# A change to a kernel

A Trainium2 kernel in Tile. Each change is traced through the code before it is run; then its result is given, and at the end why.

## The inputs

From the reference program:

~~~python
D_MODEL = 1024
BATCH = 1
SEQ = 1024
DEPTH = 1
ATT_HEADS = 16
ATT_KV_HEADS = 4
ATT_GROUP = ATT_HEADS // ATT_KV_HEADS
ATT_HEAD_DIM = 64
WINDOW = 128
DN_HEADS = 8
DN_HEAD_DIM = 128
CONV_K = 4
CHUNK = 64
D_FF = 4 * D_MODEL
ATT_Q_W = ATT_HEADS * ATT_HEAD_DIM
ATT_KV_W = ATT_KV_HEADS * ATT_HEAD_DIM
DN_W = DN_HEADS * DN_HEAD_DIM
IN_SPLITS = (ATT_Q_W, ATT_KV_W, ATT_KV_W, DN_W, DN_W, DN_W, DN_W, DN_HEADS, DN_HEADS, D_MODEL, D_MODEL)
D_IN = ATT_Q_W + 2 * ATT_KV_W + 4 * DN_W + 2 * DN_HEADS + 2 * D_MODEL
ALPHA = (2 * DEPTH) ** 0.25
BETA_INIT = (8 * DEPTH) ** -0.25
LN_EPS = 1e-5
RMS_EPS = 1e-6
ADA_SCALE = 0.2
kernel_name = "hybrid_swa_sink_gdn_parallel_deepnorm_adaln"
_drawn_inputs = setup_inputs
def setup_inputs(seed: int = 0) -> dict:
    key = jax.random.key(seed)
    ks = jax.random.split(key, 24)
    nrm = jax.random.normal
    L, D = DEPTH, D_MODEL
    dt = jnp.exp(jax.random.uniform(ks[8], (L, DN_HEADS), minval=np.log(1e-3), maxval=np.log(1e-1)))
    return {
        "x": nrm(ks[0], (BATCH, SEQ, D), jnp.float32),
        "c": nrm(ks[1], (BATCH, D), jnp.float32),
        "w_ada": nrm(ks[2], (L, D, 6 * D), jnp.float32) * (ADA_SCALE * D ** -0.5),
        "b_ada": nrm(ks[3], (L, 6 * D), jnp.float32) * 0.01,
        "w_in": nrm(ks[4], (L, D, D_IN), jnp.float32) * D ** -0.5,
        "conv_w": nrm(ks[5], (L, CONV_K, 3 * DN_W), jnp.float32) * CONV_K ** -0.5,
        "a_log": jnp.log(jax.random.uniform(ks[6], (L, DN_HEADS), minval=1.0, maxval=16.0)),
        "dt_bias": dt + jnp.log(-jnp.expm1(-dt)),
        "sinks": nrm(ks[7], (L, ATT_HEADS), jnp.float32),
        "dn_norm_w": 1.0 + 0.02 * nrm(ks[9], (L, DN_HEAD_DIM), jnp.float32),
        "w_oa": nrm(ks[10], (L, ATT_Q_W, D), jnp.float32) * ATT_Q_W ** -0.5,
        "w_ob": nrm(ks[11], (L, DN_W, D), jnp.float32) * DN_W ** -0.5,
        "w_out": nrm(ks[12], (L, D, D), jnp.float32) * (BETA_INIT * D ** -0.5),
        "ln1_g": 1.0 + 0.02 * nrm(ks[13], (L, D), jnp.float32),
        "ln1_b": 0.02 * nrm(ks[14], (L, D), jnp.float32),
        "w_ff1": nrm(ks[15], (L, D, D_FF), jnp.float32) * D ** -0.5,
        "b_ff1": 0.02 * nrm(ks[16], (L, D_FF), jnp.float32),
        "w_ff2": nrm(ks[17], (L, D_FF, D), jnp.float32) * (BETA_INIT * D_FF ** -0.5),
        "b_ff2": 0.02 * nrm(ks[18], (L, D), jnp.float32),
        "ln2_g": 1.0 + 0.02 * nrm(ks[19], (L, D), jnp.float32),
        "ln2_b": 0.02 * nrm(ks[20], (L, D), jnp.float32),
    }
def setup_inputs(seed=0):
    import zlib
    import numpy as np
    out = dict(_drawn_inputs(seed))
    spreads = {}
    factors = {'b_ada': 4.918,
     'sinks': 200.0,
     'dn_norm_w': 24.949,
     'ln1_b': 2.77,
     'b_ff1': 4.669,
     'b_ff2': 4.067,
     'ln2_g': 22.849,
     'ln2_b': 23.695,
     'w_oa': 4.531,
     'ln1_g': 2.677}
    for name, (base, spread) in spreads.items():
        noise = np.random.default_rng([zlib.crc32(name.encode()), seed]).standard_normal(out[name].shape)
        drawn = base * np.exp(spread * noise) if base else spread * noise
        out[name] = __import__('jax').numpy.asarray(drawn.astype(out[name].dtype))
    for name, factor in factors.items():
        out[name] = (out[name] * factor).astype(out[name].dtype)
    return out
~~~

## The kernel

This version passes the check below. Parts that the changes do not touch are left out, as marked.

~~~python
import heapq
from contextlib import ExitStack
import concourse.bass as bass
import concourse.tile as tile
from concourse import mybir
from concourse._compat import with_exitstack
from concourse.masks import make_identity
F32 = mybir.dt.float32
F32R = mybir.dt.float32r
BF16 = mybir.dt.bfloat16
AF = mybir.ActivationFunctionType
ALU = mybir.AluOpType
# ... lines 13 to 15 left out
P = 128
D = 1024
S = 1024
KT = D // P
NT = S // P
HALF = 512
# ... lines 22 to 29 left out
def hybrid_layer_kernel(ctx: ExitStack, tc: tile.TileContext,
# ... lines 31 to 35 left out
    w_ada, b_ada, w_in, conv_w = w_ada[0], b_ada[0], w_in[0], conv_w[0]
# ... lines 37 to 40 left out
    V, A, G, T = nc.vector, nc.scalar, nc.gpsimd, nc.tensor
    const = ctx.enter_context(tc.tile_pool(name="const", bufs=1))
    wp = ctx.enter_context(tc.tile_pool(name="wp", bufs=4))
    big = ctx.enter_context(tc.tile_pool(name="big", bufs=1))
    ps = ctx.enter_context(tc.tile_pool(name="ps", bufs=2, space=PSUM))
    dram = ctx.enter_context(tc.tile_pool(name="dram", bufs=1, space=DRAM))
    def psum(tag, bufs, name=None):
# ... lines 48 to 52 left out
    attn_d = dram.tile([KT, P, S], F32, name="attn_d")
# ... lines 54 to 56 left out
    og_d = dram.tile([KT, P, S], F32, name="og_d")
    kt_d = dram.tile([8, P, S], F32, name="kt_d")
    kd_d = dram.tile([8, P, S], F32, name="kd_d")
    e_d = dram.tile([8, P, S], F32, name="e_d")
    re_d = dram.tile([8, P, S], F32, name="re_d")
# ... lines 62 to 78 left out
    amask = const.tile([P, 2 * P], F32, name="amask")
# ... lines 80 to 90 left out
    c_col = const.tile([P, KT], F32, name="c_col")
    nc.sync.dma_start(out=c_col, in_=c.rearrange("(k p) -> p k", p=P))
    rows_a = wp.tile([P, P], F32, tag="wl", name="rows_a")
    rows_b = wp.tile([P, P], F32, tag="wl", name="rows_b")
# ... lines 95 to 97 left out
    for src, n in ((b_ada, 48), (ln1_g, KT), (ln1_b, KT), (b_ff1, D_FF // P), (dn_norm_w, 1)):
# ... lines 99 to 103 left out
    for dst, src in ((cols, rows_a), (convc, rows_b)):
        t = psum("a", 2)
        T.transpose(t[:, 0:P], src, ident)
        V.tensor_copy(out=dst, in_=t[:, 0:P])
    bada, g1c, b1c = cols[:, 0:48], cols[:, 48:56], cols[:, 56:64]
    bf1, normw = cols[:, 64:96], cols[:, 96:97]
    convw = convc[:, 0:96].rearrange("p (j k) -> p j k", j=4)
    sinkc = const.tile([P, 16], F32, name="sinkc")
    nc.gpsimd.dma_start(out=sinkc, in_=sinks[None, :].partition_broadcast(P))
    dtb = const.tile([P, 8], F32, name="dtb")
    nc.gpsimd.dma_start(out=dtb, in_=dt_bias[None, :].partition_broadcast(P))
    alog = const.tile([P, 8], F32, name="alog")
    nc.gpsimd.dma_start(out=alog, in_=a_log[None, :].partition_broadcast(P))
    A.activation(out=c_col, in_=c_col, func=AF.Silu)
# ... lines 118 to 134 stand in the diff
    CH, NL = 2, 6
    NF = D_FF // P
# ... lines 137 to 150 stand in the diff
        wseq += [in_cols(w_in, col + h * P) for col in (C_DQ, C_DV, C_Z)]
    wseq += [in_cols(w_oa, f * P) for f in range(KT)] + [in_cols(w_ob, f * P) for f in range(KT)]
    for q in range(4):
        for kh in range(2):
            wseq.append((w_out[kh * 512:(kh + 1) * 512, q * Q:(q + 1) * Q].rearrange("(k p) c -> p k c", p=P),
                         [P, 4, Q], None))
    def ff2_rows(f, spare=None):
        return (w_ff2[f * P:(f + 1) * P, :], [P, D], spare)
    wseq += [in_cols(w_ff1, f * P) for f in range(CH)]
    for i in range(NC):
        n = CH if i < NC - 1 else 4
        wseq += [in_cols(w_ff1, (CH * (i + 1) + f) * P) for f in range(n)]
# ... lines 163 to 175 stand in the diff
        res = []
        for half in range(2):
            sl = slice(half * HALF, (half + 1) * HALF)
            t = mm_tile()
            for k in range(KT):
                T.matmul(t, lhsT=wh[:, k, :], rhs=xh[k][:, sl], start=k == 0, stop=False)
                T.matmul(t, lhsT=wh[:, k, :], rhs=xl[k][:, sl], start=False, stop=False)
                T.matmul(t, lhsT=wl[:, k, :], rhs=xh[k][:, sl], start=False, stop=k == KT - 1)
            res.append(t)
        return res
    halves = [slice(0, HALF), slice(HALF, 2 * HALF)]
    events, count, order = [], [0], [0]
# ... lines 188 to 220 stand in the diff
            t = wp.tile([P, 4, n], F32, tag=tag, name="adaw")
            nc.sync.dma_start(out=t, in_=w_ada[kh * 512:(kh + 1) * 512, lo:lo + n].rearrange("(k p) c -> p k c", p=P))
            ts.append(t)
        m = n // P
        if rows:
# ... lines 226 to 228 left out
            acc = pool.tile([1, n], F32, tag="adarow", name="adarow", bufs=2)
            A.activation(out=acc, in_=t[0:1, 0:n], func=AF.Copy)
        else:
            acc = pool.tile([P, n], F32, tag="adaacc", name="adaacc", bufs=2)
# ... lines 233 to 243 left out
        V.tensor_tensor(out=dst, in0=t[:, 0:m], in1=bada[:, lo // P:lo // P + m], op=ALU.add)
# ... lines 245 to 252 left out
    gp_pool = tc.tile_pool(name="gp", bufs=2, side="right")
    gpool = gp_pool.__enter__()
    vhl_pool = tc.tile_pool(name="vhl", bufs=1, side="right")
# ... lines 256 to 262 left out
    with tc.tile_pool(name="p0", bufs=1, side="right") as p0:
# ... lines 264 to 308 left out
    beta, g, negegc, ekd, last = (small(n) for n in ("beta", "g", "negegc", "ekd", "last"))
    irk, rk, nbrk2, brk, kdc = (small(n) for n in ("irk", "rk", "nbrk2", "brk", "kdc"))
# ... lines 311 to 313 left out
    with tc.tile_pool(name="pa", bufs=2, side="right") as pa:
# ... lines 315 to 376 left out
                re = pa.tile([P, S], F32, tag="re", name="re", bufs=1)
                e = pa.tile([P, S], F32, tag="e", name="e")
                dl = pa.tile([P, NT, P], F32, tag="dl", name="dl", bufs=1)
# ... lines 380 to 396 left out
            pad = pool.tile([P, S + 4], F32, tag="pad", name="pad", bufs=bufs)
# ... lines 398 to 405 left out
        for h in range(8):
            kT = pa.tile([P, S], F32, tag="kT", name="kT")
# ... lines 408 to 410 left out
            junk = pa.tile([P, P], F32, tag="junk", name="junk")
            tps = []
            for half in range(2):
                tp = psum("b", 2)
                for j in range(4):
                    n = 4 * half + j
                    T.transpose(tp[:, j * P:(j + 1) * P], kT[:, n * P:(n + 1) * P], ident)
                    A.activation(out=junk, in_=tp[:, j * P:(j + 1) * P], func=AF.Square,
                                 accum_out=ssk[:, n, h:h + 1])
# ... lines 420 to 426 left out
            kd = pa.tile([P, S], F32, tag="kd", name="kd", bufs=1)
# ... lines 428 to 441 left out
                                           scalar=nbrk2[:, n, h:h + 1], in1=e[:, n * P:(n + 1) * P],
                                           op0=ALU.mult, op1=ALU.mult)
            for b in range(2):
                r = slice(64 * b, 64 * b + 64)
# ... lines 446 to 455 stand in the diff
    pb = pb_pool.__enter__()
    M = so.tile([P, 64, 64], F32, name="M")
    Mf = M.rearrange("p s c -> p (s c)")
# ... lines 459 to 461 left out
    def solve_step(s):
        w = 63 - s
        t = so.tile([P, 1024], F32, tag="st", name="stt", bufs=1)
        tv = t[:, 0:s * w].rearrange("p (a b) -> p a b", a=s)
        V.tensor_tensor(out=tv, in0=bc(M[:, 0:s, s:s + 1], [P, s, w]),
                        in1=bc(M[:, s:s + 1, s + 1:64], [P, s, w]), op=ALU.mult)
        V.tensor_tensor(out=M[:, 0:s, s + 1:64], in0=M[:, 0:s, s + 1:64], in1=tv, op=ALU.add)
    def solve_store():
        nc.gpsimd.dma_start(out=tt_d.rearrange("h b n s c -> (h b n) (s c)"), in_=Mf)
    def solve_store_t(q):
        t = so.tile([P, 16, 64], F32, tag="st", name="tc", bufs=1)
# ... lines 473 to 479 stand in the diff
    for s in range(1, 63):
        at(SOL0 + (SOL1 - SOL0) * acc_c // sum(cost), solve_step, s)
# ... lines 482 to 498 stand in the diff
        hh = pb.tile([P, S], F32R, tag=f"khh{i}", name="khh", bufs=1)
# ... lines 500 to 509 stand in the diff
        qss[j] = qs
        def done(half, pt):
            sl = halves[half]
            for i in range(2):
                r = slice(64 * i, 64 * i + 64)
                o = slice(64 - 64 * i, 128 - 64 * i)
                A.activation(out=qs[i][r, sl], in_=pt[r], func=AF.Copy, scale=0.125)
                V.scalar_tensor_tensor(out=qs[i][o, sl], in0=pt[r], scalar=0.125,
                                       in1=qs[i][r, sl].bitcast(F32), op0=ALU.mult, op1=ALU.subtract)
        return done
    def gate_done(i):
        t = gpool.tile([P, S], F32, tag="gate", name="gate")
        def done(half, pt):
            A.activation(out=t[:, halves[half]], in_=pt, func=AF.Copy)
            if half == 1:
                nc.sync.dma_start(out=(ga_d if i < KT else gb_d)[i % KT], in_=t)
        return done
    att = {}
    def att_scores(s):
        j, n = s // 8, s % 8
        hh, ll = kks[j // 2]
        qs = qss[j]
        lo = max(n - 1, 0) * P
        W = (n + 1) * P - lo
        mo = 2 * P - W
        sc = psum("a", 2)
        sm = pb.tile([P, 2, 2 * P], F32, tag="sm", name="sm")
        st = pb.tile([P, 12], F32, tag="stat", name="stat")
        for i in range(2):
# ... lines 539 to 558 stand in the diff
        tp = psum("b", 2)
        for b in range(nb):
            for i in range(2):
                T.transpose(tp[:, (2 * b + i) * P:(2 * b + i + 1) * P], sm[:, i, b * P:(b + 1) * P], ident)
# ... lines 563 to 569 stand in the diff
        ph, pl_, nb = att.pop(s)
        av = psum("c", 1)
        for b in range(nb):
            vt = vhl[:, max(n - 1, 0) + b, j // 2, :]
# ... lines 574 to 620 stand in the diff
        return slice(n * P, (n + 1) * P)
# ... lines 622 to 628 stand in the diff
        dl = nc.gpsimd.dma_start
        for i in range(2):
            r = slice(64 * i, 64 * i + 64)
            dl(out=L21[r], in_=l21_d[h, :, i::2, :])
# ... lines 633 to 645 stand in the diff
        Z = d["Z"] = big4("Z", shape=[P, 4, 64], bufs=1)
        zp = psum("b", 2)
        for n in range(NT):
# ... lines 649 to 655 stand in the diff
        xp = psum("b", 2)
        for n in range(NT):
            r, o = slice(64 * (n % 2), 64 * (n % 2) + 64), slice(64 - 64 * (n % 2), 128 - 64 * (n % 2))
# ... lines 659 to 788 stand in the diff
        heads[h]["vT"] = pce.tile([P, S], F32, tag="vT", name="vT")
# ... lines 790 to 814 stand in the diff
        if sec in (2, 5):
            b = p2.tile([1, HALF], F32, tag="adab", name="adab", bufs=1)
            nc.gpsimd.dma_start(out=b, in_=b_ada[None, lo:lo + HALF])
            T.matmul(t[0:1, :], lhsT=ones[:, 0:1], rhs=acc, start=True, stop=True)
            V.scalar_tensor_tensor(out=b, in0=t[0:1, :], scalar=1.0, in1=b, op0=ALU.add, op1=ALU.add)
            nc.gpsimd.dma_start(out=gt_d[f // 2:f // 2 + 1, halves[half]], in_=b)
        else:
            dst = (sh2 if sec == 3 else sc2)[:, 4 * half:4 * half + 4]
            for j in range(4):
                T.matmul(t[:, j:j + 1], lhsT=acc[:, j * P:(j + 1) * P], rhs=ones[:, 0:1], start=True, stop=True)
            V.tensor_tensor(out=dst, in0=t[:, 0:4], in1=bada[:, lo // P:lo // P + 4], op=ALU.add)
            if sec == 4:
                V.tensor_scalar(out=dst, in0=dst, scalar1=1.0, scalar2=None, op0=ALU.add)
        if f == 7:
            V.tensor_tensor(out=b1c, in0=b1c, in1=sc2, op=ALU.mult)
            V.tensor_tensor(out=sh2, in0=b1c, in1=sh2, op=ALU.add)
            V.tensor_tensor(out=sc2, in0=g1c, in1=sc2, op=ALU.mult)
# ... lines 832 to 866 stand in the diff
    mh, ml = [None] * KT, [None] * KT
# ... lines 868 to 875 stand in the diff
        def done(half, pt):
            sl = halves[half]
            V.tensor_tensor(out=sg[:, sl], in0=pt, in1=sg[:, sl], op=ALU.mult)
            V.tensor_tensor(out=sg[:, sl], in0=sg[:, sl], in1=ta[:, sl], op=ALU.add)
            split(mh[f][:, sl], ml[f][:, sl], sg[:, sl])
# ... lines 881 to 890 stand in the diff
            V.bn_stats(out=st[:, 6 * half:6 * half + 6], in_=r[:, halves[half]])
        V.bn_aggr(out=st[:, 12:14], in_=st[:, 0:12])
        A.activation(out=st[:, 14:15], in_=st[:, 13:14], func=AF.Sqrt, bias=eps_ln)
        V.reciprocal(out=st[:, 15:16], in_=st[:, 14:15])
    def row(dst, src):
        nc.gpsimd.dma_start(out=dst, in_=src[None, :].partition_broadcast(P))
    u2h = [big2.tile([P, S], F32R, tag=f"h{k}", name=f"u2h{k}") for k in range(KT)]
    u2l = [big2.tile([P, S], F32R, tag=f"l{k}", name=f"u2l{k}") for k in range(KT)]
    with tc.tile_pool(name="pe", bufs=2, side="right") as pe:
# ... lines 900 to 902 left out
        for q in range(4):
            qs_ = slice(q * Q, (q + 1) * Q)
            wt = next_w(2)
            for t in range(NT):
# ... lines 907 to 910 left out
                for k in range(KT):
                    wh, wl = wt[k // 4]
# ... lines 913 to 927 left out
                st = pe.tile([P, 16], F32, tag="st", name="st")
# ... lines 929 to 952 left out
    with tc.tile_pool(name="pf", bufs=2, side="right") as pf:
        acc = [big.tile([P, D], F32, tag=f"h{t}", name="acc") for t in range(NT)]
        def ff1(f):
            pst = fm_unit(u2h, u2l)
            hh = pf.tile([P, S], F32R, tag="hh", name="hh", bufs=6)
            hl = big.tile([P, S], F32R, tag=f"l{f % 6}", name="hl")
# ... lines 959 to 966 left out
        def ff2(fs, hs, first=False, last=False):
# ... lines 968 to 992 left out
                    st = pf.tile([P, 16], F32, tag="st", name="st")
# ... lines 994 to 1006 left out
        V.tensor_tensor(out=G2, in0=G2, in1=B2, op=ALU.mult)
        row(B2, ln1_b)
        V.scalar_tensor_tensor(out=B2, in0=B2, scalar=ALPHA, in1=G2, op0=ALU.mult, op1=ALU.add)
        row(G2, ln1_g)
        V.tensor_scalar(out=G2, in0=G2, scalar1=ALPHA, scalar2=None, op0=ALU.mult)
        def residual(t):
            r = pf.tile([P, D], F32, tag="hh", name="rr", bufs=6)
# ... lines 1014 to 1038 left out
        fs = list(range(NF - NL, NF))
        ff2(fs, [hs[f] for f in fs], last=True)
# ... lines 1041 to 1050 left out
    arrays, args = {}, []
# ... lines 1052 to 1055 left out
    for i, (shape, dtype) in enumerate(_OUTS):
# ... lines 1057 to 1063 left out
~~~

## The check

Each version is built for the chip and then run in the instruction-level simulator with its race detector on. The run must end, and the outputs must be finite and agree with the reference within bounds. A version can fail by a data race, a semaphore race, a deadlock, NaN or inf, wrong values, a read of memory that it has not written, or a refusal by the build. The simulator fills memory that was never written with NaN and refuses most reads of bytes that still belong to an earlier tile. Tile gives a tile its slot at its first write; tiles of one tag take their slots in the order in which the code first writes them, while other ready work may be reordered; a deadlock over slots is found when the kernel is built.

## Change 1, to the kernel above

~~~diff
--- before.py
+++ after.py
@@ -118,17 +118,15 @@
     def split(hi, lo, src):
         A.activation(out=hi, in_=src, func=AF.Copy)
         V.tensor_tensor(out=lo, in0=src, in1=hi.bitcast(F32), op=ALU.subtract)
-    def load_split(src, shape, spare):
+    def load_raw(src, shape, spare):
         raw = wp.tile(shape, F32, tag="wr", name="wr", bufs=2)
         nc.sync.dma_start(out=raw, in_=src)
+        return raw, shape, spare
+    def parts_of(raw, shape, spare):
         if spare is None:
-            hi = wp.tile(shape, F32R, tag="wh", name="wh")
-            lo = wp.tile(shape, F32R, tag="wl", name="wl")
-        else:
-            hi = big2.tile(shape, F32R, tag=f"h{spare}", name="swh")
-            lo = big2.tile(shape, F32R, tag=f"l{spare}", name="swl")
-        split(hi, lo, raw)
-        return hi, lo
+            return wp.tile(shape, F32R, tag="wh", name="wh"), wp.tile(shape, F32R, tag="wl", name="wl")
+        return (big2.tile(shape, F32R, tag=f"h{spare}", name="swh"),
+                big2.tile(shape, F32R, tag=f"l{spare}", name="swl"))
     def in_cols(w, col):
         return (w[:, col:col + P].rearrange("(k p) c -> p k c", p=P), [P, KT, P], None)
     Q = 256
@@ -137,14 +135,17 @@
     NC = (NF - NL) // CH
     wseq = [in_cols(w_in, C_DK + h * P) for h in range(8)]
     gates = [C_GA + f * P for f in range(KT)] + [C_GB + f * P for f in range(KT)]
-    units_b = [("g", 0), ("g", 1), ("k", 0), ("q", 0)]
-    gi_ = 2
-    for j in range(8):
-        grp = ([("k", 1)] if j == 2 else []) + ([("q", j + 1)] if j < 7 else [])
-        while len(grp) < (3 if j < 7 else 1):
-            grp.append(("g", gi_))
+    units_b, gi_, qi_, ki_ = [], 0, 0, 0
+    for kind in "kqggqggqggqkqggqggqggqgggg":
+        if kind == "g":
+            units_b.append((kind, gi_))
             gi_ += 1
-        units_b += grp
+        elif kind == "q":
+            units_b.append((kind, qi_))
+            qi_ += 1
+        else:
+            units_b.append((kind, ki_))
+            ki_ += 1
     for kind, i in units_b:
         wseq.append(in_cols(w_in, gates[i] if kind == "g" else (C_KA if kind == "k" else C_QA) + i * P))
     for h in range(8):
@@ -163,13 +164,18 @@
         wseq += [ff2_rows(CH * i + f) for f in range(CH)]
     wseq += [in_cols(w_ff1, f * P) for f in range(NF - 2, NF)]
     wseq += [ff2_rows(NF - NL + f, None if f < 4 else f) for f in range(NL)]
-    ready = []
+    ready, raws = [], []
     AHEAD = 2
     def next_w(n=1):
-        while len(ready) < n + AHEAD and wseq:
-            if wseq[0][2] is not None and len(ready) >= n:
-                break
-            ready.append(load_split(*wseq.pop(0)))
+        while len(ready) < n + AHEAD and (raws or wseq):
+            if not raws:
+                if wseq[0][2] is not None and len(ready) >= n:
+                    break
+                raws.append(load_raw(*wseq.pop(0)))
+            r = raws.pop(0)
+            hi, lo = parts_of(*r)
+            split(hi, lo, r[0])
+            ready.append((hi, lo))
         return [ready.pop(0) for _ in range(n)]
     def fm_unit(xh, xl):
         wh, wl = next_w()[0]
@@ -188,33 +194,56 @@
     def at(p, f, *args):
         order[0] += 1
         heapq.heappush(events, (p, order[0], f, args))
+    def after(n, f, *args):
+        at(count[0] + n, f, *args)
     def run_events(p):
         while events and events[0][0] <= p:
             _, _, f, args = heapq.heappop(events)
             f(*args)
+    def drain_events():
+        while events:
+            count[0] = max(count[0], events[0][0])
+            run_events(count[0])
+    def stream_w():
+        while len(raws) < 2 and wseq:
+            raws.append(load_raw(*wseq.pop(0)))
+        hi, lo = ready.pop(0)
+        def part(hl, raw, p):
+            split(hl[0][:, p], hl[1][:, p], raw[:, p])
+        def start():
+            if raws:
+                r = raws.pop(0)
+                hl = parts_of(*r)
+                ready.append(hl)
+                m = r[1][1] // 2
+                for i in range(2):
+                    after(16 * i, part, hl, r[0], slice(m * i, m * i + m))
+        after(16, start)
+        return hi, lo
     def stream_unit(xh, xl, done, interleave=False):
-        wh, wl = next_w()[0]
+        wh, wl = stream_w()
         ts = [None, None]
         def step(half, k):
             sl = halves[half]
             if k == 0:
                 ts[half] = mm_tile()
-            for w, xx in ((wh, xh), (wh, xl), (wl, xh)):
+            for m in range(3):
+                w, xx = ((wh, xh), (wh, xl), (wl, xh))[m]
                 run_events(count[0])
-                T.matmul(ts[half], lhsT=w[:, k, :], rhs=xx[k][:, sl], start=k == 0 and xx is xh and w is wh,
-                         stop=k == KT - 1 and w is wl)
+                T.matmul(ts[half], lhsT=w[:, k, :], rhs=xx[k][:, sl], start=k == 0 and m == 0,
+                         stop=k == KT - 1 and m == 2)
                 count[0] += 1
         if interleave:
             for k in range(KT):
                 for half in range(2):
                     step(half, k)
             for half in range(2):
-                done(half, ts[half])
+                after(1, done, half, ts[half])
         else:
             for half in range(2):
                 for k in range(KT):
                     step(half, k)
-                done(half, ts[half])
+                after(1, done, half, ts[half])
     def ada_cols(pool, dst, lo, n, tag, plus, rows):
         ts = []
         for kh in range(2):
@@ -446,10 +475,10 @@
                 nc.gpsimd.dma_start(out=md_d[h, b].rearrange("n s c -> s n c"), in_=mt[r, :, r])
             nc.gpsimd.dma_start(out=l21_d[h], in_=mt[0:64, :, 64:128])
     pv_pool.__exit__(None, None, None)
-    manual = tc.manual_schedule(engines={mybir.EngineType.PE})
+    manual = tc.manual_schedule(engines={mybir.EngineType.PE, mybir.EngineType.DVE, mybir.EngineType.Activation})
     manual.__enter__()
     Q0 = 48 * len(units_b)
-    SLOT0, SLOT, LAG = 220, 17, 24
+    SLOT0, SLOT, TURN, VAL = 128, 17, 21, 33
     psol_pool = tc.tile_pool(name="psol", bufs=1)
     so = psol_pool.__enter__()
     pb_pool = tc.tile_pool(name="pb", bufs=2, side="right")
@@ -473,7 +502,7 @@
         V.tensor_copy(out=t, in_=M[:, :, 16 * q:16 * q + 16].rearrange("p s c -> p c s"))
         nc.gpsimd.dma_start(out=t_d.rearrange("h b n c s -> (h b n) (c s)")[:, q * 1024:(q + 1) * 1024],
                             in_=t.rearrange("p c s -> p (c s)"))
-    SOL0, SOL1 = 90, 1180
+    SOL0, SOL1 = 60, 1130
     cost = [s * (63 - s) + 80 for s in range(1, 63)]
     at(SOL0, solve_init)
     acc_c = 0
@@ -482,17 +511,13 @@
         acc_c += cost[s - 1]
     at(SOL1, solve_store)
     for q in range(4):
-        at(SOL1 + 5 * q, solve_store_t, q)
-    at(SOL1 + 40, lambda: psol_pool.__exit__(None, None, None))
+        at(SOL1 + 6 + 8 * q, solve_store_t, q)
     kks, qss, kraw = {}, {}, {}
     def k_done(u):
         t = pb.tile([P, S], F32, tag="ks", name="ks", bufs=1)
         kraw[u] = t
         def done(half, pt):
             A.activation(out=t[:, halves[half]], in_=pt, func=AF.Copy)
-            if u == 0 and half == 1:
-                k_parts(0, 0)
-                k_parts(0, 1)
         return done
     def k_parts(u, i):
         t = kraw[u]
@@ -500,10 +525,13 @@
         ll = pb.tile([P, S], F32R, tag=f"kll{i}", name="kll", bufs=1)
         r = slice(64 * i, 64 * i + 64)
         o = slice(64 - 64 * i, 128 - 64 * i)
-        A.activation(out=hh[r], in_=t[r], func=AF.Copy)
-        A.activation(out=hh[o], in_=t[r], func=AF.Copy)
-        V.tensor_tensor(out=ll[r], in0=t[r], in1=hh[r].bitcast(F32), op=ALU.subtract)
-        V.tensor_copy(out=ll[o], in_=ll[r].bitcast(F32))
+        def part(sl):
+            A.activation(out=hh[r, sl], in_=t[r, sl], func=AF.Copy)
+            V.tensor_tensor(out=ll[r, sl], in0=t[r, sl], in1=hh[r, sl].bitcast(F32), op=ALU.subtract)
+            A.activation(out=hh[o, sl], in_=t[r, sl], func=AF.Copy)
+            V.tensor_copy(out=ll[o, sl], in_=ll[r, sl].bitcast(F32))
+        for half in range(2):
+            after(7 * half, part, halves[half])
         kks[2 * u + i] = (hh, ll)
     def q_done(j):
         qs = [pb.tile([P, S], F32R, tag=f"qs{i}", name="qs") for i in range(2)]
@@ -539,20 +567,29 @@
             o = sc[:, i * 2 * P:i * 2 * P + W]
             T.matmul(o, lhsT=qs[i][:, n * P:(n + 1) * P], rhs=hh[:, lo:lo + W], start=True, stop=False)
             T.matmul(o, lhsT=qs[i][:, n * P:(n + 1) * P], rhs=ll[:, lo:lo + W], start=False, stop=True)
-        for i in range(2):
-            V.tensor_tensor_reduce(out=sm[:, i, 0:W], in0=sc[:, i * 2 * P:i * 2 * P + W], in1=amask[:, mo:mo + W],
-                                   scale=1.0, scalar=sinkc[:, 2 * j + i:2 * j + i + 1], op0=ALU.add, op1=ALU.max,
-                                   accum_out=st[:, i:i + 1])
-        V.tensor_scalar(out=st[:, 2:4], in0=st[:, 0:2], scalar1=-1.0, scalar2=None, op0=ALU.mult)
-        V.tensor_tensor(out=st[:, 4:6], in0=sinkc[:, 2 * j:2 * j + 2], in1=st[:, 0:2], op=ALU.subtract)
-        for i in range(2):
-            A.activation(out=sm[:, i, 0:W], in_=sm[:, i, 0:W], func=AF.Exp, bias=st[:, 2 + i:3 + i],
-                         accum_out=st[:, 6 + i:7 + i])
-        A.activation(out=st[:, 4:6], in_=st[:, 4:6], func=AF.Exp)
-        V.tensor_tensor(out=st[:, 8:10], in0=st[:, 6:8], in1=st[:, 4:6], op=ALU.add)
-        V.reciprocal(out=st[:, 10:12], in_=st[:, 8:10])
-        for i in range(2):
-            A.activation(out=sm[:, i, 0:W], in_=sm[:, i, 0:W], func=AF.Copy, scale=st[:, 10 + i:11 + i])
+        def top():
+            for i in range(2):
+                V.tensor_tensor_reduce(out=sm[:, i, 0:W], in0=sc[:, i * 2 * P:i * 2 * P + W],
+                                       in1=amask[:, mo:mo + W], scale=1.0,
+                                       scalar=sinkc[:, 2 * j + i:2 * j + i + 1], op0=ALU.add, op1=ALU.max,
+                                       accum_out=st[:, i:i + 1])
+            V.tensor_scalar(out=st[:, 2:4], in0=st[:, 0:2], scalar1=-1.0, scalar2=None, op0=ALU.mult)
+            V.tensor_tensor(out=st[:, 4:6], in0=sinkc[:, 2 * j:2 * j + 2], in1=st[:, 0:2], op=ALU.subtract)
+        def expo():
+            for i in range(2):
+                A.activation(out=sm[:, i, 0:W], in_=sm[:, i, 0:W], func=AF.Exp, bias=st[:, 2 + i:3 + i],
+                             accum_out=st[:, 6 + i:7 + i])
+            A.activation(out=st[:, 4:6], in_=st[:, 4:6], func=AF.Exp)
+        def inv():
+            V.tensor_tensor(out=st[:, 8:10], in0=st[:, 6:8], in1=st[:, 4:6], op=ALU.add)
+            V.reciprocal(out=st[:, 10:12], in_=st[:, 8:10])
+        def scale():
+            for i in range(2):
+                A.activation(out=sm[:, i, 0:W], in_=sm[:, i, 0:W], func=AF.Copy, scale=st[:, 10 + i:11 + i])
+        after(2, top)
+        after(6, expo)
+        after(11, inv)
+        after(12, scale)
         att[s] = sm, W // P
     def att_turn(s):
         sm, nb = att.pop(s)
@@ -563,7 +600,12 @@
         F = nb * 2 * P
         ph = pb.tile([P, HALF], F32R, tag="ph", name="ph")
         pl_ = pb.tile([P, HALF], F32R, tag="pl", name="pl")
-        split(ph[:, 0:F], pl_[:, 0:F], tp[:, 0:F])
+        def parts():
+            A.activation(out=ph[:, 0:F], in_=tp[:, 0:F], func=AF.Copy)
+            after(2, low)
+        def low():
+            V.tensor_tensor(out=pl_[:, 0:F], in0=tp[:, 0:F], in1=ph[:, 0:F].bitcast(F32), op=ALU.subtract)
+        after(2, parts)
         att[s] = ph, pl_, nb
     def att_values(s):
         j, n = s // 8, s % 8
@@ -574,47 +616,60 @@
             T.matmul(av[:, 0:256], lhsT=vt, rhs=ph[:, b * 256:(b + 1) * 256], start=b == 0, stop=False)
             T.matmul(av[:, 0:256], lhsT=vt, rhs=pl_[:, b * 256:(b + 1) * 256], start=False, stop=b == nb - 1)
         bot = pb.tile([64, 256], F32, tag="bot", name="bot")
-        A.activation(out=bot, in_=av[64:128, 0:256], func=AF.Copy)
-        if n % 2 == 0:
-            att["at"] = pb.tile([P, 2 * P], F32, tag="at", name="at")
-        o = att["at"]
-        for i in range(2):
-            V.tensor_tensor(out=o[64 * i:64 * i + 64, (n % 2) * P:(n % 2 + 1) * P],
-                            in0=av[0:64, i * P:(i + 1) * P], in1=bot[:, i * P:(i + 1) * P], op=ALU.add)
-        if n % 2 == 1:
-            nc.gpsimd.dma_start(out=attn_d[j, :, (n - 1) * P:(n + 1) * P], in_=o)
+        def top():
+            A.activation(out=bot, in_=av[64:128, 0:256], func=AF.Copy)
+            after(1, join)
+        def join():
+            if n % 2 == 0:
+                att["at"] = pb.tile([P, 2 * P], F32, tag="at", name="at")
+            o = att["at"]
+            for i in range(2):
+                V.tensor_tensor(out=o[64 * i:64 * i + 64, (n % 2) * P:(n % 2 + 1) * P],
+                                in0=av[0:64, i * P:(i + 1) * P], in1=bot[:, i * P:(i + 1) * P], op=ALU.add)
+            if n % 2 == 1:
+                nc.gpsimd.dma_start(out=attn_d[j, :, (n - 1) * P:(n + 1) * P], in_=o)
+        after(2, top)
     def slot(s):
         return SLOT0 + SLOT * s
     for s in range(64):
         at(slot(s), att_scores, s)
-        at(slot(s) + LAG, att_turn, s)
-        at(slot(s) + 2 * LAG, att_values, s)
-    at(max(slot(16) + 4, 48 * (units_b.index(("k", 1)) + 1) + 12), k_parts, 1, 0)
-    at(slot(32) + 4, k_parts, 1, 1)
+        at(slot(s) + TURN, att_turn, s)
+        at(slot(s) + VAL, att_values, s)
+    at(51, k_parts, 0, 0)
+    at(65, k_parts, 0, 1)
+    at(max(slot(15) + 1, 48 * (units_b.index(("k", 1)) + 1) + 4), k_parts, 1, 0)
+    at(max(slot(31) + 1, 48 * (units_b.index(("k", 1)) + 1) + 18), k_parts, 1, 1)
     makers = {"g": gate_done, "k": k_done, "q": q_done}
     for kind, i in units_b:
         stream_unit(uh, ul, makers[kind](i))
+    psol_pool.__exit__(None, None, None)
     pce_pool = tc.tile_pool(name="pce", bufs=1)
     pce = pce_pool.__enter__()
-    pools = {}
-    def open_pc():
-        pb_pool.__exit__(None, None, None)
-        vhl_pool.__exit__(None, None, None)
-        pools["pc"] = tc.tile_pool(name="pc", bufs=2, side="right")
-        pools["p"] = pools["pc"].__enter__()
+    pb_pool.__exit__(None, None, None)
+    vhl_pool.__exit__(None, None, None)
+    pc_pool = tc.tile_pool(name="pc", bufs=2, side="right")
+    pc = pc_pool.__enter__()
     def big4(tag, dtype=F32, shape=None, bufs=2):
-        return pools["p"].tile(shape or [P, S], dtype, tag=tag, name=tag, bufs=bufs)
+        return pc.tile(shape or [P, S], dtype, tag=tag, name=tag, bufs=bufs)
+    TTs = [pc.tile([P, NT, P], F32, name=f"TT{i}", bufs=1) for i in range(2)]
+    for TT in TTs:
+        V.memset(TT[64:128, :, 0:64], 0.0)
     def conv_done(pool, wi, dst):
-        pad = pool.tile([P, S + 4], F32, tag="pad", name="pad", bufs=1)
-        V.memset(pad[:, 0:3], 0.0)
+        pads = []
         def done(half, pt):
             sl = halves[half]
+            if half == 0:
+                pads.append(pool.tile([P, S + 4], F32, tag="pad", name="pad", bufs=1))
+                V.memset(pads[0][:, 0:3], 0.0)
+            pad = pads[0]
             A.activation(out=pad[:, 3 + half * HALF:3 + (half + 1) * HALF], in_=pt, func=AF.Copy)
             A.activation(out=dst[:, sl], in_=pt, func=AF.Copy, scale=convw[:, 3, wi:wi + 1])
-            for j in (2, 1, 0):
+            def tap(j):
                 V.scalar_tensor_tensor(out=dst[:, sl], in0=pad[:, j + half * HALF:j + (half + 1) * HALF],
                                        scalar=convw[:, j, wi:wi + 1], in1=dst[:, sl], op0=ALU.mult, op1=ALU.add)
-            A.activation(out=dst[:, sl], in_=dst[:, sl], func=AF.Silu)
+            for j in range(3):
+                after(4 + 3 * j, tap, 2 - j)
+            after(13, lambda: A.activation(out=dst[:, sl], in_=dst[:, sl], func=AF.Silu))
         return done
     heads = [dict() for _ in range(8)]
     def chunk(n):
@@ -622,7 +677,7 @@
     def hd_load(h):
         d = heads[h]
         d["kT"], d["kd"], d["E"], d["Re"] = big4("kT"), big4("kd"), big4("E"), big4("Re", bufs=1)
-        TT = d["TT"] = big4("TT", shape=[P, NT, P])
+        TT = d["TT"] = TTs[h % 2]
         T1 = d["T1"] = big4("T1", shape=[P, 4, 64])
         L21 = d["L21"] = big4("L21", shape=[P, 4, 64])
         T2o = d["T2o"] = big4("T2o", shape=[64, 4, 64])
@@ -633,13 +688,10 @@
             dl(out=T1[r], in_=t_d[h, 0, i::2].rearrange("n a s -> a n s"))
             dl(out=TT[r, :, r], in_=tt_d[h, i].rearrange("n s c -> s n c"))
         dl(out=T2o, in_=tt_d[h, 1, 1::2].rearrange("n s c -> s n c"))
-        dl(out=d["kT"], in_=kt_d[h])
-        dl(out=d["E"], in_=e_d[h])
-        dl(out=d["Re"], in_=re_d[h])
-        dl(out=d["kd"], in_=kd_d[h])
-        V.memset(TT[64:128, :, 0:64], 0.0)
-        d["ssq"] = pools["p"].tile([P, NT], F32, tag="ssq", name="ssq")
-        d["sso"] = pools["p"].tile([P, NT], F32, tag="sso", name="sso")
+        for t, src in (("kT", kt_d), ("E", e_d), ("Re", re_d), ("kd", kd_d)):
+            nc.sync.dma_start(out=d[t], in_=src[h])
+        d["ssq"] = pc.tile([P, NT], F32, tag="ssq", name="ssq")
+        d["sso"] = pc.tile([P, NT], F32, tag="sso", name="sso")
         d["vr"], d["o"] = big4("vr"), big4("o")
     def hd_z(h):
         d = heads[h]
@@ -649,7 +701,7 @@
             r, o = slice(64 * (n % 2), 64 * (n % 2) + 64), slice(64 - 64 * (n % 2), 128 - 64 * (n % 2))
             m = n // 2
             T.matmul(zp[o, m * 64:(m + 1) * 64], lhsT=d["L21"][r, m, :], rhs=d["T1"][r, m, :], start=True, stop=True)
-        A.activation(out=Z.rearrange("p n s -> p (n s)"), in_=zp[:, 0:256], func=AF.Copy)
+        after(2, lambda: A.activation(out=Z.rearrange("p n s -> p (n s)"), in_=zp[:, 0:256], func=AF.Copy))
     def hd_x(h):
         d = heads[h]
         TT, Z = d["TT"], d["Z"]
@@ -659,130 +711,148 @@
             m = n // 2
             T.matmul(xp[r, m * 64:(m + 1) * 64], lhsT=Z[o, m, :],
                      rhs=d["T2o"][:, m, :] if n % 2 else TT[64:128, n, 64:128], start=True, stop=True)
-        for i in range(2):
-            A.activation(out=TT[0:64, i::2, 64:128],
-                         in_=xp[64 * i:64 * i + 64, 0:256].rearrange("p (n c) -> p n c", n=4), func=AF.Copy)
+        def put():
+            for i in range(2):
+                A.activation(out=TT[0:64, i::2, 64:128],
+                             in_=xp[64 * i:64 * i + 64, 0:256].rearrange("p (n c) -> p n c", n=4), func=AF.Copy)
+        after(2, put)
     def junk():
-        return pools["p"].tile([P, P], F32, tag="junk", name="junk")
+        return pc.tile([P, P], F32, tag="junk", name="junk")
     def hd_qturn(h, half):
         d = heads[h]
         tp = psum("b", 2)
         for j in range(4):
             T.transpose(tp[:, chunk(j)], d["qT"][:, chunk(4 * half + j)], ident)
-        for j in range(4):
+        def sq(j):
             n = 4 * half + j
             A.activation(out=junk(), in_=tp[:, chunk(j)], func=AF.Square, accum_out=d["ssq"][:, n:n + 1])
+        for j in range(4):
+            after(2 + j, sq, j)
     def hd_kq(h, half):
         d = heads[h]
         kq = psum("b", 2)
         for j in range(4):
             cs = chunk(4 * half + j)
             T.matmul(kq[:, chunk(j)], lhsT=d["kT"][:, cs], rhs=d["qT"][:, cs], start=True, stop=True)
-        for j in range(4):
+        def low(j):
             n = 4 * half + j
             V.scalar_tensor_tensor(out=d["E"][:, chunk(n)], in0=kq[:, chunk(j)], scalar=rk[:, n, h:h + 1],
                                    in1=d["E"][:, chunk(n)], op0=ALU.mult, op1=ALU.mult)
-        sl = halves[half]
-        V.tensor_tensor(out=d["qT"][:, sl], in0=d["qT"][:, sl], in1=d["Re"][:, sl], op=ALU.mult)
+        def dec():
+            sl = halves[half]
+            V.tensor_tensor(out=d["qT"][:, sl], in0=d["qT"][:, sl], in1=d["Re"][:, sl], op=ALU.mult)
+        for j in range(4):
+            after(3 + j, low, j)
+        after(8, dec)
     def hd_vturn(h, half):
         d = heads[h]
         tp = psum("b", 2)
         for j in range(4):
             T.transpose(tp[:, chunk(j)], d["vT"][:, chunk(4 * half + j)], ident)
-        for j in range(4):
+        def put(j):
             n = 4 * half + j
             V.tensor_scalar(out=d["vr"][:, chunk(n)], in0=tp[:, chunk(j)], scalar1=irk[:, n, h:h + 1], scalar2=None,
                             op0=ALU.mult)
+        for j in range(4):
+            after(2 + j, put, j)
     def hd_a(h, n):
         d = heads[h]
         if n:
             kS = psum("a", 2)
             T.matmul(kS[:, 0:P], lhsT=d["kT"][:, chunk(n)], rhs=d["St"], start=True, stop=True)
-            rhs = d["rhs"] = pools["p"].tile([P, P], F32, tag="rhs", name="rhs")
-            V.scalar_tensor_tensor(out=rhs, in0=kS[:, 0:P], scalar=negegc[:, n, h:h + 1], in1=d["vr"][:, chunk(n)],
-                                   op0=ALU.mult, op1=ALU.add)
+            rhs = d["rhs"] = pc.tile([P, P], F32, tag="rhs", name="rhs")
+            after(1, lambda: V.scalar_tensor_tensor(out=rhs, in0=kS[:, 0:P], scalar=negegc[:, n, h:h + 1],
+                                                    in1=d["vr"][:, chunk(n)], op0=ALU.mult, op1=ALU.add))
         else:
             d["rhs"] = d["vr"][:, chunk(0)]
     def hd_b(h, n):
         d = heads[h]
         Wp = psum("a", 2)
         T.matmul(Wp[:, 0:P], lhsT=d["TT"][:, n, :], rhs=d["rhs"], start=True, stop=True)
-        vn = d["vn"] = pools["p"].tile([P, P], F32, tag="vn", name="vn")
-        A.activation(out=vn, in_=Wp[:, 0:P], func=AF.Copy, scale=brk[:, n, h:h + 1])
+        vn = d["vn"] = pc.tile([P, P], F32, tag="vn", name="vn")
+        after(1, lambda: A.activation(out=vn, in_=Wp[:, 0:P], func=AF.Copy, scale=brk[:, n, h:h + 1]))
     def hd_c(h, n):
         d = heads[h]
         cs = chunk(n)
-        S2 = None
+        S1, vn = d.get("St"), d["vn"]
         if n < NT - 1:
             sp = psum("a", 2)
-            T.matmul(sp[:, 0:P], lhsT=d["kd"][:, cs], rhs=d["vn"], start=True, stop=True)
-            S2 = pools["p"].tile([P, P], F32, tag="St", name="St")
-            if n:
-                V.scalar_tensor_tensor(out=S2, in0=d["St"], scalar=last[:, n, h:h + 1], in1=sp[:, 0:P],
-                                       op0=ALU.mult, op1=ALU.add)
-            else:
-                V.tensor_copy(out=S2, in_=sp[:, 0:P])
+            T.matmul(sp[:, 0:P], lhsT=d["kd"][:, cs], rhs=vn, start=True, stop=True)
+            S2 = d["St"] = pc.tile([P, P], F32, tag="St", name="St")
+            def state():
+                if n:
+                    V.scalar_tensor_tensor(out=S2, in0=S1, scalar=last[:, n, h:h + 1], in1=sp[:, 0:P],
+                                           op0=ALU.mult, op1=ALU.add)
+                else:
+                    V.tensor_copy(out=S2, in_=sp[:, 0:P])
+            after(1, state)
         op_ = psum("c", 1)
         if n:
-            T.matmul(op_[:, 0:P], lhsT=d["qT"][:, cs], rhs=d["St"], start=True, stop=False)
-        T.matmul(op_[:, 0:P], lhsT=d["E"][:, cs], rhs=d["vn"], start=n == 0, stop=True)
-        A.activation(out=junk(), in_=op_[:, 0:P], func=AF.Square, accum_out=d["sso"][:, n:n + 1])
-        V.tensor_copy(out=d["o"][:, cs], in_=op_[:, 0:P])
-        d["St"] = S2
+            T.matmul(op_[:, 0:P], lhsT=d["qT"][:, cs], rhs=S1, start=True, stop=False)
+        T.matmul(op_[:, 0:P], lhsT=d["E"][:, cs], rhs=vn, start=n == 0, stop=True)
+        def put():
+            A.activation(out=junk(), in_=op_[:, 0:P], func=AF.Square, accum_out=d["sso"][:, n:n + 1])
+            V.tensor_copy(out=d["o"][:, cs], in_=op_[:, 0:P])
+        after(4, put)
     def hd_norm(h):
         d = heads[h]
-        fs = pools["p"].tile([P, NT], F32, tag="fs", name="fs")
+        fs = pc.tile([P, NT], F32, tag="fs", name="fs")
         V.tensor_scalar(out=fs, in0=d["ssq"], scalar1=RMS_EPS * P * P, scalar2=None, op0=ALU.mult)
         V.tensor_tensor(out=fs, in0=fs, in1=d["sso"], op=ALU.add)
         A.activation(out=fs, in_=fs, func=AF.Sqrt, scale=1.0 / P, bias=eps_q)
-        V.reciprocal(out=fs, in_=fs)
-        for n in range(NT):
+        def sc(n):
+            if n == 0:
+                V.reciprocal(out=fs, in_=fs)
             V.tensor_scalar(out=d["o"][:, chunk(n)], in0=d["o"][:, chunk(n)], scalar1=fs[:, n:n + 1], scalar2=None,
                             op0=ALU.mult)
+        for n in range(NT):
+            after(11 + n, sc, n)
     def hd_out(h, half):
         d = heads[h]
         tp = psum("b", 2)
         for j in range(4):
             T.transpose(tp[:, chunk(j)], d["o"][:, chunk(4 * half + j)], ident)
-        V.scalar_tensor_tensor(out=d["sz"][:, halves[half]], in0=tp, scalar=normw, in1=d["sz"][:, halves[half]],
-                               op0=ALU.mult, op1=ALU.mult)
-        if half == 1:
-            nc.gpsimd.dma_start(out=og_d[h], in_=d["sz"])
+        def put():
+            V.scalar_tensor_tensor(out=d["sz"][:, halves[half]], in0=tp, scalar=normw, in1=d["sz"][:, halves[half]],
+                                   op0=ALU.mult, op1=ALU.mult)
+            if half == 1:
+                nc.gpsimd.dma_start(out=og_d[h], in_=d["sz"])
+        after(2, put)
     def sz_done(h):
         def done(half, pt):
             if half == 0:
                 heads[h]["sz"] = big4("sz")
             A.activation(out=heads[h]["sz"][:, halves[half]], in_=pt, func=AF.Silu)
         return done
-    OPEN = slot(63) + 2 * LAG + 2
-    at(OPEN, open_pc)
     HOP = 6
     for h in range(8):
         b = Q0 + 144 * h
-        late = max(OPEN + 1, b)
-        at(late, hd_load, h)
+        at(b, hd_load, h)
         for half in range(2):
-            at(max(b + 48 + 24 * half, late + 10), hd_qturn, h, half)
-            at(max(b + 54 + 24 * half, late + 24), hd_kq, h, half)
-            at(b + 97 + 24 * half, hd_vturn, h, half)
-        at(late + 24, hd_z, h)
-        at(late + 32, hd_x, h)
-        R = b + 138
+            at(b + 50 + 24 * half, hd_qturn, h, half)
+            at(b + 54 + 24 * half, hd_kq, h, half)
+            at(b + 98 + 24 * half, hd_vturn, h, half)
+        at(b + 30, hd_z, h)
+        at(b + 38, hd_x, h)
+        R = b + 140
         for n in range(NT):
             at(R + 3 * HOP * n, hd_a, h, n)
             at(R + 3 * HOP * n + HOP, hd_b, h, n)
             at(R + 3 * HOP * n + 2 * HOP, hd_c, h, n)
         at(R + 3 * HOP * NT, hd_norm, h)
-        at(R + 3 * HOP * NT + 24, hd_out, h, 0)
-        at(R + 3 * HOP * NT + 30, hd_out, h, 1)
-    ah, al = [None] * KT, [None] * KT
+        at(R + 3 * HOP * NT + 19, hd_out, h, 0)
+        at(R + 3 * HOP * NT + 24, hd_out, h, 1)
+    ah, al, araw = [None] * KT, [None] * KT, [None] * KT
     def attn_load(k):
-        raw = (wp.tile([P, S], F32, tag="wr", name="ar", bufs=2) if k % 2 else
-               gpool.tile([P, S], F32, tag="gate", name="ar"))
-        nc.sync.dma_start(out=raw, in_=attn_d[k])
+        ga, re = (gpool, "gate", 2), (pc, "Re", 1)
+        pool, tag, n = (ga, ga, re, (pce, "pad", 1), (pce, "vT", 1), ga, ga, re)[k]
+        araw[k] = pool.tile([P, S], F32, tag=tag, name="ar", bufs=n)
+        nc.sync.dma_start(out=araw[k], in_=attn_d[k])
+    def attn_split(k):
         ah[k] = big.tile([P, S], F32R, tag=f"h{k}", name="ah")
         al[k] = big.tile([P, S], F32R, tag=f"l{k}", name="al")
-        split(ah[k], al[k], raw)
+        for half in range(2):
+            split(ah[k][:, halves[half]], al[k][:, halves[half]], araw[k][:, halves[half]])
     for h in range(8):
         heads[h]["qT"] = pce.tile([P, S], F32, tag="qT", name="qT", bufs=2)
         stream_unit(uh, ul, conv_done(pce, h, heads[h]["qT"]))
@@ -790,25 +860,27 @@
         stream_unit(uh, ul, conv_done(pce, 16 + h, heads[h]["vT"]))
         if h == 7:
             for k in range(KT):
-                at(count[0] + 6 * (k + 1), attn_load, k)
+                at(count[0] + (0, 0, 0, 14, 30, 13, 19, 25)[k], attn_load, k)
+                at(count[0] + 6 * (k + 1) + 1, attn_split, k)
         stream_unit(uh, ul, sz_done(h), interleave=h == 7)
-    def ada_sum(p2, f):
-        sec, half = (2, 5, 3, 4)[f // 2], f % 2
-        lo = sec * D + half * HALF
-        acc = p2.tile([P, HALF], F32, tag="adaacc", name="adaacc", bufs=4)
-        for kq in range(4):
-            w2 = p2.tile([P, 2, HALF], F32, tag="adaq", name="adaq", bufs=3)
-            nc.sync.dma_start(out=w2, in_=w_ada[kq * 256:(kq + 1) * 256, lo:lo + HALF]
-                              .rearrange("(k p) c -> p k c", p=P))
-            for j in range(2):
-                k = 2 * kq + j
-                if k == 0:
-                    V.tensor_scalar(out=acc, in0=w2[:, j, :], scalar1=c_col[:, 0:1], scalar2=None, op0=ALU.mult)
-                else:
-                    V.scalar_tensor_tensor(out=acc, in0=w2[:, j, :], scalar=c_col[:, k:k + 1], in1=acc,
-                                           op0=ALU.mult, op1=ALU.add)
-        return acc
-    def ada_part(p2, f, acc):
+    accs = {}
+    def ada_load(f, kq):
+        lo = (2, 5, 3, 4)[f // 2] * D + (f % 2) * HALF
+        w2 = p2.tile([P, 2, HALF], F32, tag="adaq", name="adaq", bufs=3)
+        nc.sync.dma_start(out=w2, in_=w_ada[kq * 256:(kq + 1) * 256, lo:lo + HALF]
+                          .rearrange("(k p) c -> p k c", p=P))
+        if kq == 0:
+            accs[f] = p2.tile([P, HALF], F32, tag="adaacc", name="adaacc", bufs=3)
+        for j in range(2):
+            after(18 + 4 * j, ada_add, accs[f], w2[:, j, :], 2 * kq + j)
+        if kq == 3:
+            after(30, ada_part, f, accs[f])
+    def ada_add(acc, w, k):
+        if k == 0:
+            V.tensor_scalar(out=acc, in0=w, scalar1=c_col[:, 0:1], scalar2=None, op0=ALU.mult)
+        else:
+            V.scalar_tensor_tensor(out=acc, in0=w, scalar=c_col[:, k:k + 1], in1=acc, op0=ALU.mult, op1=ALU.add)
+    def ada_part(f, acc):
         sec, half = (2, 5, 3, 4)[f // 2], f % 2
         lo = sec * D + half * HALF
         t = psum("a", 2)
@@ -832,35 +904,37 @@
     def ya_done(f):
         t = gpool.tile([P, S], F32, tag="gate", name="ga")
         nc.gpsimd.dma_start(out=t, in_=ga_d[f])
-        A.activation(out=t, in_=t, func=AF.Sigmoid)
+        after(20, lambda: A.activation(out=t, in_=t, func=AF.Sigmoid))
         def done(half, pt):
             V.tensor_tensor(out=t[:, halves[half]], in0=pt, in1=t[:, halves[half]], op=ALU.mult)
             if half == 1:
                 nc.gpsimd.dma_start(out=ta_d[f], in_=t)
         return done
     YA = Q0 + 48 * 24
-    CLOSE = R + 3 * HOP * NT + 32
+    CLOSE = R + 3 * HOP * NT + 30
     oh, ol = [None] * KT, [None] * KT
     def og_load(k):
-        oh[k] = pools["b"].tile([P, S], F32R, tag=f"h{k}", name=f"oh{k}")
-        ol[k] = pools["b"].tile([P, S], F32R, tag=f"l{k}", name=f"ol{k}")
-        raw = wp.tile([P, S], F32, tag="wr", name="or", bufs=2)
+        raw = p2.tile([P, S], F32, tag="adaq", name="or", bufs=3)
         nc.sync.dma_start(out=raw, in_=og_d[k])
-        split(oh[k], ol[k], raw)
+        oh[k] = big2.tile([P, S], F32R, tag=f"h{k}", name=f"oh{k}")
+        ol[k] = big2.tile([P, S], F32R, tag=f"l{k}", name=f"ol{k}")
+        for half in range(2):
+            after(18 + 4 * half, lambda s: split(oh[k][:, s], ol[k][:, s], raw[:, s]), halves[half])
     def open_p2():
-        pools["pc"].__exit__(None, None, None)
+        nonlocal big2, p2, p2_pool
+        pc_pool.__exit__(None, None, None)
         pce_pool.__exit__(None, None, None)
-        pools["b"] = ctx.enter_context(tc.tile_pool(name="big2", bufs=1))
-        pools["p2c"] = tc.tile_pool(name="p2", bufs=2, side="right")
-        pools["p2"] = pools["p2c"].__enter__()
-        for k in range(KT):
-            at(CLOSE + 8 + 24 * k, og_load, k)
-        for f in range(KT):
-            at(CLOSE + 12 + 44 * f, ada_go, f)
-    accs = {}
-    def ada_go(f):
-        accs[f] = ada_sum(pools["p2"], f)
-        at(count[0] + 120, lambda: ada_part(pools["p2"], f, accs[f]))
+        big2 = ctx.enter_context(tc.tile_pool(name="big2", bufs=1))
+        p2_pool = tc.tile_pool(name="p2", bufs=2, side="right")
+        p2 = p2_pool.__enter__()
+        uses = []
+        for i in range(32):
+            if i < KT:
+                uses.append((og_load, i))
+            uses.append((ada_load, i // 4, i % 4))
+        for i, u in enumerate(uses):
+            after(2 + 13 * i, *u)
+    big2 = p2 = p2_pool = None
     at(CLOSE, open_p2)
     for f in range(KT):
         stream_unit(ah, al, ya_done(f), interleave=f == 0)
@@ -868,8 +942,8 @@
     def yb_done(f):
         sg = gpool.tile([P, S], F32, tag="gate", name="sg")
         nc.gpsimd.dma_start(out=sg, in_=gb_d[f])
-        A.activation(out=sg, in_=sg, func=AF.Sigmoid)
-        ta = pools["p2"].tile([P, S], F32, tag="adaq", name="ta", bufs=3)
+        after(16, lambda: A.activation(out=sg, in_=sg, func=AF.Sigmoid))
+        ta = p2.tile([P, S], F32, tag="ta", name="ta", bufs=1)
         nc.gpsimd.dma_start(out=ta, in_=ta_d[f])
         mh[f] = big.tile([P, S], F32R, tag=f"h{f}", name="mh")
         ml[f] = big.tile([P, S], F32R, tag=f"l{f}", name="ml")
@@ -881,10 +955,9 @@
         return done
     for f in range(KT):
         stream_unit(oh, ol, yb_done(f))
-    run_events(10 ** 9)
+    drain_events()
     manual.__exit__(None, None, None)
-    big2 = pools["b"]
-    pools["p2c"].__exit__(None, None, None)
+    p2_pool.__exit__(None, None, None)
     gp_pool.__exit__(None, None, None)
     def stats(r, st):
         for half in range(2):
~~~

### Trace

1. Hunks in order.
 - `load_split` becomes `load_raw` and `parts_of` (tags `wr`, `wh`, `wl`).
 - `units_b` comes from a 26-letter string.
 - `next_w` gains the list `raws`.
 - `after`, `drain_events` and `stream_w` are new; `done` is deferred by 1 (mm PSUM tiles).
 - Manual order now covers PE, DVE and Activation; SLOT0, TURN, VAL and SOL0/SOL1 change.
 - `k_parts`, the attention stages (PSUM a, b, c; tags `sm`, `stat`, `ph`, `pl`, `bot`, `at`) and the head stages split into deferred events.
 - `psol`, `pb`, `vhl` close after the loop; `TT` becomes two fixed tiles, zeroed once.
 - `attn_load` uses tags `gate`, `Re`, `pad`, `vT`; the ada work and `og_load` use `adaq`; `ta` gets its own tag; `adaacc` goes from 4 to 3 buffers.

2. Weight order. The string has 2 k, 8 q and 16 g, so 26 units and Q0 = 1248; `wseq` is built from the same list. Before streaming, `next_w` leaves two entries in `ready`. The first `stream_w` loads two raws and pops one entry. At +16 `start` appends the tiles, with parts at +16 and +32. Later units hold one raw, load one, and the third raw's splits were emitted by +32 of the preceding unit, so `wr` with 2 buffers suffices. The new `wh` at +16 needs the slot of a finished unit. For `[P, 4, Q]`, m = 2 and both halves are covered. After the last unit `ready` holds 2 and `raws` 1; `next_w(2)` takes raws first. Order is kept.

3. k timing. k0 finishes half 1 at 49; `k_parts(0,0)` emits at 51 and 58, `(0,1)` at 65 and 72. slot(0) = 128. k1 is unit 11 and finishes at 577. `(1,0)` runs at max(384, 580) = 580 and 587, after slot(15) = 383, the last user of `khh0`. `(1,1)` runs at 656 and 663, after slot(31) = 655. slot(32) = 672. The `ks` tile of k1 is first written at 553, after 72.

4. q timing. The q units are 1, 4, 7, 10, 12, 15, 18, 21, with halves complete at 97, 241, 385, 529, 625, 769, 913, 1057. Their first slots are 128, 264, 400, 536, 672, 808, 944, 1080. Every one is later. Reuse with 2 buffers: q2 first writes at 361 against slot(7) = 247; q4 at 601 against slot(23) = 519; q7 at 1033 against slot(47) = 927.

5. One attention slot: scores +0, top +2, expo +6, inv +11, scale +12, transposes +21, `parts` +23, `low` +25, values +33, `top` +35, `join` +36. `sm` of s+2 is first written at +36, after the transposes at +21. The single bank `c` is read to +36 and reused at +50. Slot 63 ends at 1199 + 36 = 1235, under the last trip at 1247, so `pb_pool.__exit__` leaves no pending user. The last solver store is at 1130 + 6 + 24 = 1160, before `psol` closes and before `hd_load(0)` at 1248.

6. Head stage, b = Q0 + 144h. conv q: half 0 at +25, Silu +38; half 1 at +49, Silu +62. `hd_qturn` is at +50 and +74, `hd_kq` at +54 and +78, with `dec` at +62 and +86 after both reads of raw `qT`. v: Silu at +86 and +110, `hd_vturn` at +98 and +122. The `pad` of the q unit has its last tap at +59; the v unit writes `pad` at +73. R = b + 140; `vr` is complete at +127. In the scan `rhs`, `vn` and the state are each emitted 1 after their matmul and used from 6 after it. `hd_c` takes `S1` and `vn` as locals before replacing `d["St"]`, so its deferred `state` reads the right tile. The last put is at R+142, norm R+144, scales R+155 to R+162, out R+163.

7. Does the single memset of `TT[64:128, :, 0:64]` survive? DMAs write only `TT[r, :, r]` (diagonal blocks), and `put` in `hd_x` writes `TT[0:64, i::2, 64:128]`. Nothing printed writes the zero block. Head h+2 loads at b+288; head h's last `hd_b` is at b+272. The two tiles carry different names and no tag; whether a name alone gives a tag of its own rests on the builder, though `small(n)` hints that it does.

8. attn loads, C = count before the last unit. Splits at C+7, 13, ..., 49; the interleaved unit last reads `uh[k]` at C+6k+5, always earlier. Loads: 5 at C+13 takes the slot split at C+7; 6 at C+19 that of C+13; 7 (`Re`) at C+25 after C+19. `pad` at C+14 is b+110, after the tap at b+107. `vT` at C+30 is b+126, after `hd_vturn` at b+122. ya0 reads `ah[7]` only from C+90.

9. Can the deferred `done` deadlock PE against V or A? After an interleaved unit both PSUM tiles wait until +1, while the next unit's first matmul may want one of them. A cycle would need a V or A instruction ahead of `done` that depends on a PE instruction behind that matmul. `ada_part` has PE and V in one event, but it begins only after CLOSE = YA+170, and interleaved units end at YA and YA+48. The head events there defer their consumers. `fm_unit` already keeps two mm tiles alive, and an ordinary unit finds its slot free. No cycle.

10. Pool switch. The last `hd_out` put is at R+170, and `open_p2` at R+174, so `pc` and `pce` have no pending users. `nonlocal` names are bound later in the enclosing body, before the event runs. The 40 uses start 13 apart; `adaq` is last read at +22 and reused at +39. `og_load(7)` is at CLOSE+184, splits to +206, and yb begins at CLOSE+214. Last `ada_part` at CLOSE+539, inside yb, which ends at CLOSE+598. Accumulations +18, +22, then part at +30, in order.

11. `ta` with one buffer: the DMA for f is emitted at the unit's start, before V's half 1 read of f-1 at +1. That read depends on unit f-1's matmuls and its own tiles, not on the new DMA. It waits, without a cycle. Sigmoid at +16 precedes `done` at +25.

12. Space. With p2: big 64 KiB, big2 64, wp 40 (`wh` 16, `wl` 16, `wr` 8), gp 8, p2 12 + 6 + 2 + 4 = 24, so 200 KiB = 204800 bytes plus const. Attention phase: big 64, wp 40, gp 8, `so` 20, pb 52 plus 128 bytes, and vhl, which by its indexing looks like 16: 204928 bytes plus const. That phase is unchanged in tiles and fits, so the new 2 KiB in p2 is not the peak. The Trainium skill gives about 208 KiB usable.

13. New operands: each V instruction has at most one PSUM input, as in `hd_a` and `hd_out`. The skill's PSUM page allows at most one. GpSimd touches only DMA here.

14. `drain_events` runs the final `done` at count+1 before `p2_pool` closes. No fault is found. The riskiest access is the `ah[k]` write over `uh[k]`, closed by the `6 * (k + 1) + 1` split time; the remaining doubt is slot behaviour under the three-engine manual order. The forecast is a pass.

Verdict before the run: it passes the check (chance of passing: 82 in 100).

### Result

The version passed the check.

## Why change 1 passed

A near version deadlocked:

~~~text
DeadlockException: Deadlock detected!
Tile pad_6489 (needed by I-6490, InstMemset from kernel.py::659) is waiting for a slot of tag 'pad' (without tag= or offset=, a tile's tag is its name) of pool 'pce' (bufs=1); all of that tag's slots are held by pad_6376.
Tile wr_6607 (needed by I-6608, InstDMACopy from kernel.py::123) is waiting for a slot of tag 'wr' (without tag= or offset=, a tile's tag is its name) of pool 'wp' (bufs=2); all of that tag's slots are held by wr_6378, wr_6491.
[cut]
~~~

From that version to this one:

~~~diff
--- before.py
+++ after.py
@@ -656,8 +656,11 @@
         V.memset(TT[64:128, :, 0:64], 0.0)
     def conv_done(pool, wi, dst):
-        pad = pool.tile([P, S + 4], F32, tag="pad", name="pad", bufs=1)
-        V.memset(pad[:, 0:3], 0.0)
+        pads = []
         def done(half, pt):
             sl = halves[half]
+            if half == 0:
+                pads.append(pool.tile([P, S + 4], F32, tag="pad", name="pad", bufs=1))
+                V.memset(pads[0][:, 0:3], 0.0)
+            pad = pads[0]
             A.activation(out=pad[:, 3 + half * HALF:3 + (half + 1) * HALF], in_=pt, func=AF.Copy)
             A.activation(out=dst[:, sl], in_=pt, func=AF.Copy, scale=convw[:, 3, wi:wi + 1])
~~~

The tightest place is the single `pad` slot of pool `pce`, with DVE and Activation now in manual order. The q unit's taps are deferred by `after(4 + 3 * j, tap, 2 - j)`: with b the head's first count, its half 1 arrives at b+49 and the taps fall at b+53, b+56 and b+59.

The near version issued `V.memset(pad[:, 0:3], 0.0)` when `conv_done` was called, so the v unit's memset was placed at b+48, ahead of those taps on DVE. It needed the slot that only they free, and they stood behind it. The message names this wait: `pad_6489`, needed by I-6490 InstMemset, with the slot held by `pad_6376`. The `wr_6607` wait is likely a consequence, since the splits that free `wr_6378` and `wr_6491` also use DVE.

The passing version makes the tile and memset under `if half == 0:` inside `done`. The v unit's memset then comes at b+73, after b+59, and the next head's at b+169, after the v unit's last tap at b+107.

The rule comes from the code and the stated slot behaviour: on a manually ordered engine, a first write must stand after the instructions there that release its slot.

On a chip. No chip run of this version is shown, and a pass in the simulator leaves that open.

The trace in hindsight. Step 6 decided it: "last tap at +59; the v unit writes `pad` at +73" is the order the near version lacked, though the step did not point to the memset's move into `done`. Step 2 is false in "the third raw's splits were emitted by +32 of the preceding unit": those are the first raw's splits, which free the slot the third raw takes; the third is split two units later. Step 7 left open whether a name serves as a tag; the near version's message says it does without `tag=` or `offset=`. Step 9 tested waits through PE and not a slot wait between two DVE instructions, the form that failed. Step 12 guessed `vhl` at 16 KiB and gave no figure for const, whose size rests on left-out lines.

To carry over. When consumers are deferred on an engine put under manual order, check for each single-buffer tag that the next tile's first write on that engine is issued after the previous tile's last deferred use.
